# A change to a kernel

A Trainium2 kernel in raw Bass. Each change is traced through the code before it is run; then its result is given, and at the end why.

## The inputs

From the reference program:

~~~python
D_MODEL = 2048
BATCH = 1
SEQ = 256
DEPTH = 2
GRID_W = 64
CTX_LEN = 256
D_MLSTM = D_MODEL // 2
N_MLSTM_HEADS = 4
MLSTM_HEAD_DIM = D_MLSTM // N_MLSTM_HEADS
MLSTM_CHUNK = 64
QK_CONV = 3
N_DIR = 2
D_POOL = D_MODEL - D_MLSTM
POOL_WINDOWS = (2, 4, 8, 16)
N_POOL_GROUPS = len(POOL_WINDOWS)
POOL_GROUP_DIM = D_POOL // N_POOL_GROUPS
N_GATE = 2 * N_DIR * N_MLSTM_HEADS
N_IN_EVEN = 5 * D_MLSTM + N_GATE + 2 * D_POOL
EVEN_SPLITS = (D_MLSTM, 2 * D_MLSTM, 3 * D_MLSTM, 4 * D_MLSTM, 5 * D_MLSTM,
               5 * D_MLSTM + N_GATE, 5 * D_MLSTM + N_GATE + D_POOL)
D_SGU = D_MODEL
N_SGU_HEADS = 8
SGU_HEAD_DIM = D_SGU // N_SGU_HEADS
SGU_CHUNK = 128
N_IN_ODD = 3 * D_SGU
N_EVEN = (DEPTH + 1) // 2
N_ODD = DEPTH // 2
DEEPNORM_ALPHA = (2.0 * DEPTH) ** 0.25
DEEPNORM_BETA = (8.0 * DEPTH) ** -0.25
LN_EPS = 1e-5
DEPTH_2 = 1
N_MEM = 256
RET_HEADS = 8
RET_QK_DIM = 128
RET_V_DIM = 256
D_RET_QK = RET_HEADS * RET_QK_DIM
D_RET_V = RET_HEADS * RET_V_DIM
def setup_inputs(seed=0):
    out = dict(first_inputs(seed))
    for name, value in second_inputs(seed + 1).items():
        if name != "x":
            out[name + "_2"] = value
    return out
def setup_inputs(seed=0):
    import zlib
    import numpy as np
    out = dict(_drawn_inputs(seed))
    spreads = {}
    factors = {'ctx': 5.785,
     'c_ctx': 3.019,
     'ada_b': 4.972,
     'conv_qk': 4.685,
     'b_igate': 200.0,
     'b_fgate': 2.854,
     'mh_norm_g': 8.0,
     'pool_scale': 8.0,
     'sgu_ln_g': 8.0,
     'sgu_ln_b': 8.0,
     'b_sp': 7.042,
     'norm_mix_w_2': 7.474,
     'ret_gn_w_2': 8.0,
     'rnn_conv_b_2': 8.0,
     'rg_b_a_2': 38.954,
     'rg_b_x_2': 29.124,
     'norm_xa_w_2': 8.0,
     'norm_mem_w_2': 8.0,
     'norm_ffn_w_2': 19.94,
     'ffn_conv_b_2': 39.084,
     'final_norm_w_2': 20.14}
    for name, (base, spread) in spreads.items():
        noise = np.random.default_rng([zlib.crc32(name.encode()), seed]).standard_normal(out[name].shape)
        drawn = base * np.exp(spread * noise) if base else spread * noise
        out[name] = __import__('jax').numpy.asarray(drawn.astype(out[name].dtype))
    for name, factor in factors.items():
        out[name] = (out[name] * factor).astype(out[name].dtype)
    return out
~~~

## The kernel

This version passes the check below. Parts that the changes do not touch are left out, as marked.

~~~python
from contextlib import ExitStack
import numpy as np
import concourse.bass as bass
import concourse.mybir as mybir
F32 = mybir.dt.float32
F32R = mybir.dt.float32r
I32 = mybir.dt.int32
ALU = mybir.AluOpType
ACT = mybir.ActivationFunctionType
AX = mybir.AxisListType.X
P = 128
T = 256
D = 2048
DC = D // P
NCOL = 512
KU = 2
UNIT = KU * NCOL
RING = 4
# ... lines 19 to 24 left out
XA_H, XA_D = 4, 512
FF = 5632
FC = FF // P
ALPHA = float((2.0 * 2) ** 0.25)
LN_EPS, GN_EPS, RMS_EPS = 1e-5, 1e-5, 1e-6
# ... lines 30 to 36 stand in the diff
MOD_CHUNKS = 64
VA = MLSTM_D + 1
# ... lines 39 to 50 left out
for _name, _n in PARAM_COLUMNS:
    COL[_name] = _at
# ... lines 53 to 74 stand in the diff
        self.n = len(self.kinds)
# ... lines 76 to 82 stand in the diff
    Stage("lat_v", "w_v", "T", 1),
    Stage("lat_q", "w_q", "F", 1, act=1, dve=1),
    Stage("lat_o", "w_o", "T", 1, act=1, dve=1),
    Stage("pool_u", "w_pool_u", "T", 1, act=1),
    Stage("mlstm_z", "w_mlstm_z", "F", 1, act=2, dve=1, ready=1),
# ... lines 88 to 115 left out
for _s in STAGES:
    _s.u0, _s.g0, _s.f0 = _u, _g, _f
    _s.ready = int(_s.ready)
    _u += _s.total
    _g += _s.groups * _s.iters
    _f += _s.groups * _s.iters if _s.mode == "F" else 0
    _a += _s.act * _s.iters
    _d += _s.dve * _s.iters
    ACT_DONE[_s.name], DVE_DONE[_s.name] = _a, _d
STAGE = {_s.name: _s for _s in STAGES}
# ... lines 126 to 143 stand in the diff
          "lat_q": spread(16, 11), "lat_o": spread(16, 12), "pool_u": spread(16, 9), "mlstm_z": spread(16, 13),
          "pool_z": spread(16, 10), "even_out": range(0, 16, 2), "sgu_u": spread(32, 18), "sgu_z": spread(26, 14)}
MOD_PLACE = {}
for _s in STAGES:
    for _j in MOD_AT.get(_s.name, ()):
        MOD_PLACE[_s.name, _j] = len(MOD_PLACE)
assert len(MOD_PLACE) == 2 * MOD_CHUNKS
MOD_AHEAD = 5
# ... lines 152 to 168 stand in the diff
ROW_SUM_AT = 20
MIX_SUMS_AT = 13
# ... lines 171 to 175 left out
MOD_ISSUE = {}
_order = [(_s.name, _j) for _s in STAGES for _j in range(_s.n if _s.iters == 1 else 0)]
# ... lines 178 to 184 stand in the diff
    ("rglru", 16, 36, 16), ("xa_norm", 1, 1, 0), ("attention", 12, 12, 8),
    ("ffn_norm", 1, 1, 0), ("final", 1, 1, 4),
]
BEFORE, AFTER = {}, {}
# ... lines 189 to 192 left out
    AFTER[_name] = dict(_c)
# ... lines 194 to 222 left out
class Steps:
    def __init__(self, eng, own, sems):
        self.eng, self.own, self.sems, self.at, self.n = eng, own, sems, 0, 0
    def wait(self, **need):
        for k, n in need.items():
            self.eng.wait_ge(self.sems[k], BEFORE[SECTIONS[self.at][0]][k] + n)
    def done(self, instruction):
        instruction.then_inc(self.sems[self.own], 1)
        self.n += 1
    def end(self, name):
        assert SECTIONS[self.at][0] == name, (name, SECTIONS[self.at])
        before, after = BEFORE[name][self.own], AFTER[name][self.own]
        assert self.n == after - before, (name, self.own, self.n, after - before)
        self.n = 0
        self.at += 1
class Count:
    def __init__(self):
        self.v, self.i, self.step = 0, None, 0
    def add(self, n=1):
# ... lines 242 to 246 left out
    before = [c.v for c, _ in counts]
# ... lines 248 to 257 left out
class Half:
    def __init__(self, pair, k):
        self.pair, self.k = pair, k
# ... lines 261 to 263 left out
def build(nc, t):
    ctx = ExitStack()
    with ctx:
        at = [-(-nc.sbuf_base // 64) * 64]
        def place(name, shape, dt, offset):
            return nc.alloc_sbuf_tensor_at(name, shape, dt, offset=offset)
# ... lines 270 to 274 left out
        raw = sb("raw", [P, RING, KU, NCOL])
        w_hi = sb("w_hi", [P, RING, KU, NCOL], F32R)
        w_lo = sb("w_lo", [P, RING, KU, NCOL], F32R)
# ... lines 278 to 283 left out
        def wk(name, shape, offset, dt=F32):
            assert offset + int(np.prod(shape[1:])) * 4 <= 88 * 1024, name
            return place(name, shape, dt, work + offset)
# ... lines 287 to 296 stand in the diff
        small = wk("small", [4, 4], 17 * K)
        distance = wk("distance", [P, 4, T], 18 * K)
# ... lines 299 to 301 left out
        b_hi, b_lo = Half(b_pair, 0), Half(b_pair, 1)
# ... lines 303 to 343 left out
        assert a_pair_at + 2 * FC * T * 4 == work + 56 * K
        h_hi, h_lo = Half(h_pair, 0), Half(h_pair, 1)
        y_out = wk("y_out", [P, DC, T], 56 * K)
# ... lines 347 to 353 stand in the diff
        ident = sb("ident", [P, P])
        ones = sb("ones", [P, P])
        pick = sb("pick", [4, 4, P])
        mod = sb("mod", [P, 96, 2])
# ... lines 358 to 365 left out
        rg_w = place("rg_w", [P, DC, 2, P], F32, cond_wide_at)
        ratio_last = place("ratio_last", [P, DC // 2, T], F32, cond_wide_at)
        assert (D + MOD_RING * KU * NCOL) * 4 >= DC * 2 * P * 4 and ratio_last.shape[1] * T == DC * P
        stats = sb("stats", [P, 16, 6])
# ... lines 370 to 375 stand in the diff
        assert at[0] <= nc.sbuf_usable_end, (at[0], nc.sbuf_usable_end)
        acc = ctx.enter_context(nc.psum_tensor("acc", [P, 4, NCOL], F32))
        msc = ctx.enter_context(nc.psum_tensor("msc", [P, 4, NCOL], F32))
# ... lines 379 to 385 left out
        def col(name, c):
            return prm[:, bass.ds(COL[name] + c, 1)]
# ... lines 388 to 393 left out
        def sem(name):
            return ctx.enter_context(nc.semaphore(name))
# ... lines 396 to 401 stand in the diff
        wide_in, wide_set = sem("wide_in"), sem("wide_set")
        chunks_high = sem("chunks_high")
        act_done, dve_done, pair_ready = sem("act_done"), sem("dve_done"), sem("pair_ready")
        consts_in, params_in, x_in, cond_in = sem("consts_in"), sem("params_in"), sem("x_in"), sem("cond_in")
        mem_in = [sem(f"mem_in{q}") for q in range(4)]
        ctx_in, again_in, pool_in, sgu_in = sem("ctx_in"), sem("again_in"), sem("pool_in"), sem("sgu_in")
        ret_in, rg_in, xa_in, mask_in = sem("ret_in"), sem("rg_in"), sem("xa_in"), sem("mask_in")
        kv_stored = [sem("kv_stored0"), sem("kv_stored1")]
        y_stored = sem("y_stored")
        pe_step, act_step, dve_step = sem("pe_step"), sem("act_step"), sem("dve_step")
        step_sems = dict(pe=pe_step, act=act_step, dve=dve_step)
        eps_set = sem("eps_set")
        gate_rows = sem("gate_rows")
# ... lines 415 to 422 left out
        def loaded(stage, j, i=0):
            place = ring_place(stage, j)
            return raw_landed[place % RING], i * (stage.n // RING * 16) + 16 * (place // RING + 1)
        @block.sync
        def _(sp):
            nc.sync.dma_start(cond[:], t["cond"]).then_inc(cond_in, 16)
            def load_mod(stage, j):
                for n in MOD_ISSUE.get((stage.name, j), ()):
                    if n >= MOD_RING:
                        sp.wait_ge(mod_summed, n - MOD_RING + 1)
                    nc.sync.dma_start(mod_raw[:, n % MOD_RING], t["w_mod"][n]).then_inc(mod_landed[n % MOD_RING], 16)
            def load_mem():
# ... lines 435 to 459 stand in the diff
                        u = stage.u0 + j
                        if stage.name == "ctx_k" and j == 2:
                            sp.wait_ge(pe_step, AFTER["mod"]["pe"])
                            nc.sync.dma_start(cond_wide[:], t["cond_row"].partition_broadcast(P)).then_inc(wide_in, 16)
                        if stage.name == "ctx_k" and j == 12:
                            sp.wait_ge(pair_ready, PAIR["ctx"])
                            nc.sync.dma_start(x[:], t["x"]).then_inc(x_in, 16)
                        if stage.name == "even_out" and j == 10:
                            sp.wait_ge(dve_done, DVE_DONE["pool_z"])
                            nc.sync.dma_start(mem[:], t["mem"]).then_inc(again_in, 16)
                        if stage.name == "odd_out" and j == 10:
                            sp.wait_ge(pe_step, AFTER["sgu_mix"]["pe"])
                            nc.sync.dma_start(mem[:], t["mem"]).then_inc(again_in, 16)
                        if stage.iters == 1:
                            load_mod(stage, j)
                        if stage.name == "rnn_x" and j == 2 * RING:
                            sp.wait_ge(mod_summed, 2 * MOD_CHUNKS)
                            nc.sync.dma_start(rg_w[:], t["rg_w"]).then_inc(rg_in, 16)
                        if stage.name == "mix_out" and j == 10:
                            sp.wait_ge(dve_done, DVE_DONE["rnn_proj"])
                            sp.wait_ge(kv_stored[0], 16 * 5)
                            sp.wait_ge(kv_stored[1], 16 * 5)
                            nc.sync.dma_start(flat(xa_kf), t["mem_k"]).then_inc(xa_in, 16)
                            nc.sync.dma_start(flat(xa_vt), t["mem_v"]).then_inc(xa_in, 16)
                        sp.wait_ge(lo_done, i * stage.n + (u + 1))
# ... lines 485 to 491 left out
            for stage in STAGES:
                if stage.name == "lat_o":
                    sp.wait_ge(unit_used, used(STAGE["lat_v"]))
# ... lines 495 to 497 left out
                if stage.name == "pool_u":
                    sp.wait_ge(pe_step, AFTER["mlstm"]["pe"])
                    nc.sync.dma_start(pool_w[:], t["pool_w"]).then_inc(pool_in, 16)
                if stage.name == "sgu_v":
                    sp.wait_ge(pe_step, AFTER["pool"]["pe"])
                    nc.sync.dma_start(w_sp[:], t["w_sp"]).then_inc(sgu_in, 16)
                    nc.sync.dma_start(b_sp[:], t["b_sp"]).then_inc(sgu_in, 16)
# ... lines 505 to 511 stand in the diff
            for q in range(4):
                sp.wait_ge(dve_step, BEFORE["final"]["dve"] + q + 1)
                nc.sync.dma_start(t["out"][:, 4 * q:4 * q + 4, :], y_out[:, 4 * q:4 * q + 4, :]).then_inc(y_stored, 16)
            sp.wait_ge(y_stored, 4 * 16)
        @block.tensor
        def _(pe):
            steps = Steps(pe, "pe", step_sems)
            pe.sem_inc(unit_used, RING)
            pe.sem_inc(acc_free, 2)
            pe.sem_inc(ada_free, 3)
            def run(name, pair, ready, batch=0, between=None, side=None):
                stage = STAGE[name]
                for i in rounds(pe, stage.iters):
                    if not batch:
                        pe.wait_ge(pair_ready, ready)
                    for j, (kind, g, k, ends) in enumerate(stage.kinds):
                        u = stage.u0 + j
                        slot = u % RING
# ... lines 530 to 548 stand in the diff
                            pe.wait_ge(lo_done, u + 1 + RING)
                            w_h = w_hi[:, slot].rearrange("p a b -> p (a b)")
                            w_l = w_lo[:, slot].rearrange("p a b -> p (a b)")
                            for c in range(UNIT // P):
                                kc = UNIT // P * k + c
# ... lines 554 to 557 left out
                            mm.then_inc(unit_used, 1)
# ... lines 559 to 561 left out
                        if first:
                            pe.wait_ge(acc_free, i * stage.groups + (stage.g0 + g + 1))
                        chunks = 2 * KU if stage.mode == "F" else KU
                        if batch and g == 0 and (chunks * k % batch == 0 or chunks > batch):
                            pe.wait_ge(pair_ready, ready + (chunks * k + max(chunks, batch)) // batch)
                        pe.wait_ge(lo_done, i * stage.n + (u + 1 + RING))
                        w_h = w_hi[:, slot].rearrange("p a b -> p (a b)")
                        w_l = w_lo[:, slot].rearrange("p a b -> p (a b)")
                        for c in range(chunks):
                            kc = chunks * k + c
                            begin, end = first and c == 0, last and c == chunks - 1
# ... lines 573 to 589 left out
                        mm.then_inc(unit_used, 1)
# ... lines 591 to 595 left out
            def sums_of(stage, with_mean=False):
                for q in range(4):
                    pe.wait_ge(dve_done, DVE_DONE[stage] - STAGE[stage].dve * STAGE[stage].iters // 4 * (3 - q))
                    if with_mean:
                        pe.matmul(msc[:, 1, 0:T], ones[:], buf_c[:, q, :], start=(q == 0), stop=(q == 3))
                    mm = pe.matmul(msc[:, 0, 0:T], ones[:], buf_b[:, q, :], start=(q == 0), stop=(q == 3))
# ... lines 602 to 632 stand in the diff
                    for tt in range(2):
                        mm = pe.transpose(msc[:, 0, 8 * r + 4 * tt:8 * r + 4 * tt + 4],
                                          rows[:, first + r, tt * P:(tt + 1) * P], ident[0:4, 0:4])
# ... lines 636 to 695 left out
            for r in range(8):
# ... lines 697 to 699 left out
                else:
                    pe.wait_ge(acc_free, STAGE["lat_o"].g0 + 2)
# ... lines 702 to 855 left out
            def rg_gates(first):
                def side(j):
# ... lines 858 to 860 left out
                    if c == 0:
                        pe.wait_ge(rg_in, 16)
                        pe.wait_ge(dve_done, DVE_DONE["rnn_x"])
                        pe.wait_ge(act_step, AFTER["retention"]["act"])
                        pe.wait_ge(pair_ready, PAIR["ret_proj"])
# ... lines 866 to 885 left out
            def attention(first):
                def side(j):
# ... lines 888 to 907 left out
                    if step == 2:
                        steps.wait(act=3 * h + 2)
                        if h:
                            pe.wait_ge(pair_ready, PAIR["xa"] + h)
# ... lines 912 to 925 left out
            for h in range(8):
                pe.wait_ge(dve_done, DVE_DONE["ffn_down"] - 2 * (7 - h))
                mm = pe.matmul(msc[:, 0, 0:T], ones[:], (buf_c if h % 2 else buf_b)[:, h // 2, :], start=(h == 0), stop=(h == 7))
            steps.done(mm)
# ... lines 930 to 938 stand in the diff
            rests = []
            first, stop = window or (0, stage.n)
            for j in range(first, stop):
                kind, g, _, ends = stage.kinds[j % stage.n]
# ... lines 943 to 956 left out
        def walk_stage(eng, stage, split, epilogues, side, *counts):
            if stage is LAST:
                for i in range(stage.iters):
                    walk(stage, i, split, epilogues, i == stage.iters - 1)
            elif stage.name == "ffn_up":
                walk(stage, 0, split, epilogues, window=(0, 1))
                for i in rounds(eng, stage.iters - 1, *counts):
                    walk(stage, i, split, epilogues, window=(1, stage.n + 1))
                walk(stage, stage.iters - 1, split, epilogues, window=(1, stage.n))
            else:
                for i in rounds(eng, stage.iters, *counts):
                    walk(stage, i, split, epilogues, side=side, early=bool(side))
        @block.scalar
        def _(act):
            steps = Steps(act, "act", step_sems)
            done, dve = Count(), Count()
            def split(stage, i, j):
                u = stage.u0 + j
                slot = u % RING
                source, landed, value = raw_of(stage, i, j)
                act.wait_ge(landed, value)
                act.wait_ge(unit_used, i * stage.n + (u + 1))
                nc.scalar.copy(w_hi[:, slot], source).then_inc(hi_done, 1)
# ... lines 980 to 982 left out
            def forget_exp(i, g, n_used):
                def rest():
                    steps.wait(dve=1)
                    steps.done(nc.scalar.activation(gate_tmp[64:P, 2, :], gate_tmp[64:P, 1, :], ACT.Exp, scale=-1.0))
# ... lines 987 to 995 stand in the diff
                    if stage.mode == "T":
# ... lines 997 to 999 left out
                    nc.scalar.copy(halves_b[:], low_part(stage, g)).then_inc(part_copied, 1)
                    def whole():
# ... lines 1002 to 1008 stand in the diff
                def group(i, g):
# ... lines 1010 to 1059 left out
                if q == 7:
                    steps.end(name)
# ... lines 1062 to 1088 stand in the diff
                    steps.end("mod")
                if j >= CTX_AT:
                    if j == CTX_AT:
                        act.wait_ge(dve_step, AFTER["mod"]["dve"])
                        act.wait_ge(ctx_in, 16)
                    high(j - CTX_AT, 0)
            def store_keys(i, g):
                slot = g % 2
                act.wait_ge(dve_done, dve.add())
                nc.scalar.dma_start(t["mem_k"][:, g * (4 * T):(g + 1) * (4 * T)], kv_stage[:, slot, :]).then_inc(kv_stored[slot], 16)
                ran(act.nop())
            def store_values(name):
                def group(i, g):
                    n, first = KV_GROUP[name] + g, bank(STAGE[name], g)
                    slot, out = n % 2, n - 4
                    act.wait_ge(kv_stored[slot], 16 * (1 + n // 2))
# ... lines 1105 to 1109 left out
                    nc.scalar.dma_start(t["mem_v"].rearrange("p (t n) -> p t n", t=2)[:, :, out * NCOL:(out + 1) * NCOL],
                                        kv_stage[:, slot, :].rearrange("p (t n) -> p t n", t=2)).then_inc(kv_stored[slot], 16)
# ... lines 1112 to 1139 left out
            def wide_and_last(j):
                if j == 0:
                    high(7, 0)
                if j == 4:
                    act.wait_ge(wide_in, 16)
                    nc.scalar.activation(cond_wide[:], cond_wide[:], ACT.Silu).then_inc(wide_set, 1)
            def last_keys(name):
                act.wait_ge(dve_done, DVE_DONE[name])
                nc.scalar.activation(kf[:, 4:8, :].rearrange("p a b -> p (a b)"), flat(buf_b), ACT.Silu).then_inc(act_done, 1)
            run("ctx_k", conv_silu(kf, last_later=True), side=wide_and_last)
            def key_tokens(j):
# ... lines 1151 to 1164 left out
                if j > 8:
                    act.wait_ge(unit_used, RING + STAGE["ctx_v"].u0 + j)
# ... lines 1167 to 1170 left out
            def first_states(j):
                if j == 0:
                    act.wait_ge(unit_used, used(STAGE["ctx_v"]))
# ... lines 1174 to 1192 left out
            def mlstm_exps(r):
# ... lines 1194 to 1196 left out
                for j in range(2):
                    mm = nc.scalar.activation(weight[:, first + j, :], distance[:, first + j, :], ACT.Exp,
                                              bias=columns[:, (4 + d) * 2 + j, h:h + 1])
# ... lines 1200 to 1216 left out
            nc.scalar.activation(qf[:, 4:8, :].rearrange("p a b -> p (a b)"), flat(buf_b), ACT.Silu).then_inc(act_done, 1)
# ... lines 1218 to 1222 left out
            act.wait_ge(dve_step, AFTER["mlstm"]["dve"])
# ... lines 1224 to 1386 left out
            def rg_gates(first):
                def side(j):
# ... lines 1389 to 1397 left out
                    steps.done(nc.scalar.activation(buf_b[:, 2 + c % 2, :], msc[:, c % 2, T:2 * T], ACT.Tanh,
                                                    bias=lam[:, 2, c:c + 1], scale=0.5))
# ... lines 1400 to 1431 left out
            def attention(first):
                def side(j):
                    h, step = head_at(first + j)
                    if step == 0:
                        steps.wait(dve=2 * h + 1)
                        for tt in range(2):
                            mm = nc.scalar.activation(prob[:, tt, :], msc[:, 0, tt * T:(tt + 1) * T], ACT.Exp,
                                                      bias=soft[:, 2 + tt:3 + tt], scale=XA_D ** -0.5,
# ... lines 1440 to 1490 left out
        def _(pool):
            for n, section in enumerate(("ctx_gates", "lat_exp")):
                pool.wait_ge(dve_step, BEFORE[section]["dve"] + 2)
# ... lines 1494 to 1517 left out
        def _(dve):
# ... lines 1519 to 1521 left out
            def split(stage, i, j):
                u = stage.u0 + j
                slot = u % RING
                dve.wait_ge(hi_done, i * stage.n + (u + 1))
                source, _, _ = raw_of(stage, i, j)
                vec.tensor_tensor(w_lo[:, slot], source, w_hi[:, slot].bitcast(F32), ALU.subtract).then_inc(lo_done, 1)
# ... lines 1528 to 1548 left out
            def gates_out(i, g, n_used):
                return lambda: make_gates(n_used)
            def make_gates(n_used):
                dve.wait_ge(unit_used, n_used)
# ... lines 1553 to 1562 left out
            def run(name, group, between=None, side=None, dest=None, scale=None, by_half=False):
                stage = STAGE[name]
                def finish(i, g, n_used):
# ... lines 1566 to 1575 left out
                    dve.wait_ge(part_copied, i * stage.groups + (stage.f0 + g + 1))
# ... lines 1577 to 1586 left out
                    return whole if g % 2 or scale or by_half else None
                def aside(j):
# ... lines 1589 to 1595 stand in the diff
            def none(n=1):
                def group(i, g):
# ... lines 1598 to 1617 left out
            def pair_step(hi, lo, make, q, name, before=None):
                if 2 <= q < 10:
                    p = q - 2
                    steps.wait(act=p + 1)
                    vec.tensor_tensor(lo[:, 2 * p:2 * p + 2, :], buf_a[:, 2 * (p % 2):2 * (p % 2) + 2, :],
                                      hi[:, 2 * p:2 * p + 2, :].bitcast(F32), ALU.subtract).then_inc(pair_ready, 1)
# ... lines 1624 to 1658 left out
                dve.drain()
            dve.sem_inc(lo_done, RING)
# ... lines 1661 to 1689 stand in the diff
                if j == MEM_TAKE_AT:
                    steps.wait(pe=2)
                    vec.tensor_copy(mem_scale, msc[:, 0, 0:2 * P:P])
                    steps.end("mem_norm")
                if j == MOD_TURN:
                    steps.wait(pe=1)
                    make_mod()
                    steps.done(dve.drain())
                    steps.end("mod")
# ... lines 1699 to 1718 left out
            def keys_out(i, g):
                if g % 2 == 0:
                    dve.wait_ge(kv_stored[g // 2 % 2], 16 * (1 + g // 4))
# ... lines 1722 to 1734 stand in the diff
                dve.drain()
            def modulated(q, slab, which, n):
                for c in range(2 * q, 2 * q + 2):
                    vec.tensor_scalar(buf_a[:, 2 * (q % 2) + c % 2, :], slab[:, c, :], mod[:, 16 + c, which:which + 1],
# ... lines 1739 to 1984 left out
                    mm = vec.scalar_tensor_tensor(lo[:, c, :], mem[:, c, :], col("norm_mem", c), hi[:, c, :].bitcast(F32),
                                                  ALU.mult, ALU.subtract)
# ... lines 1987 to 2362 left out
def lay_out(i):
    const = constants()
    bias = spread_heads(np.concatenate([i["b_igate"][0].reshape(1, -1), i["b_fgate"][0].reshape(1, -1)], axis=1)).T
# ... lines 2366 to 2391 left out
    gate = spread_heads(w[:, 5 * n_m:5 * n_m + 16])
# ... lines 2393 to 2398 left out
    for name, first in (("w_sgu_u", 0), ("w_sgu_v", D), ("w_sgu_z", 2 * D)):
# ... lines 2400 to 2404 left out
    first = 0
# ... lines 2406 to 2417 left out
def kernel(**inputs):
# ... lines 2419 to 2426 left out
    t["mem_k"] = nc.dram_tensor("mem_k", (P, DC * T), F32).ap()
# ... lines 2428 to 2432 left out
~~~

## The check

Each version is built for the chip and then run in the instruction-level simulator with its race detector on. The run must end, and the outputs must be finite and agree with the reference within bounds. A version can fail by a data race, a semaphore race, a deadlock, NaN or inf, wrong values, a read of memory that it has not written, or a refusal by the build. The simulator fills memory that was never written with NaN and refuses most reads of bytes that still belong to an earlier tile.

## Change 1, to the kernel above

~~~diff
--- before.py
+++ after.py
@@ -30,7 +30,7 @@
 GATE_UNITS = DC * P // UNIT
 ADA_GROUPS = 8
 ADA_UNITS = ADA_GROUPS * DC // KU
-ADA_FIRST = 6
+ADA_TILES = 4
 ADA_RING = 4
 ADA_OVER = 22
 MOD_RING = 2
@@ -53,22 +53,14 @@
     _at += _n
 N_PARAM = _at
 class Stage:
-    def __init__(self, name, weights, mode, iters, group_units=DC // KU, groups=2, ada=None, gate=False, act=1, dve=0, ready=0, first_unit=0):
+    def __init__(self, name, weights, mode, iters, group_units=DC // KU, groups=2, gate=False, act=1, dve=0, ready=0, first_unit=0):
         self.name, self.weights, self.mode, self.iters, self.first_unit = name, weights, mode, iters, first_unit
         self.act, self.dve, self.ready = act * groups, dve * groups, ready * groups
         if mode == "F":
             groups, group_units = 2 * groups, group_units // 2
-        self.group_units, self.groups, self.ada, self.gate = group_units, groups, ada, gate
+        self.group_units, self.groups, self.gate = group_units, groups, gate
         self.n_w = groups * group_units
         self.kinds = [("w", *divmod(n, group_units), (n + 1) % group_units == 0) for n in range(self.n_w)]
-        if ada:
-            a = [("a", *divmod(n, DC // KU), (n + 1) % (DC // KU) == 0) for n in range(*ada)]
-            first = ADA_FIRST if ada[0] == 0 else 0
-            mixed, a = a[:first], a[first:]
-            for n, w in enumerate(self.kinds):
-                begin, end = (-(-min(m, ADA_OVER) * len(a) // ADA_OVER) for m in (n, n + 1))
-                mixed += [w] + a[begin:end]
-            self.kinds = mixed
         if gate:
             at = self.kinds.index(("w", 0, 3, True)) + 1
             self.kinds[at:at] = [("x", 0, k, k == GATE_UNITS - 1) for k in range(GATE_UNITS)]
@@ -76,7 +68,7 @@
         self.total = self.n * iters
         assert iters == 1 or self.n % RING == 0
 STAGES = [
-    Stage("mem_k", "w_xa_k", "F", 1, groups=4, ada=(0, ADA_UNITS), dve=1),
+    Stage("mem_k", "w_xa_k", "F", 1, groups=4, dve=1),
     Stage("ctx_k", "w_k", "F", 1, gate=True, act=1, dve=1),
     Stage("ctx_v", "w_v", "T", 1),
     Stage("lat_k", "w_k", "F", 1, gate=True, act=1, dve=1),
@@ -126,18 +118,16 @@
 LAST = STAGES[-1]
 MODE_OF = {_s.weights: _s.mode for _s in STAGES}
 AHEAD = {_s.name: STAGES[min(_n + 1, len(STAGES) - 1)] for _n, _s in enumerate(STAGES)}
-PLACE = {"w": [], "a": []}
-for _s in STAGES[:1]:
-    for _j, _kind in enumerate(_s.kinds):
-        PLACE[_kind[0]].append((_s.name, _j))
-UNIT_OF = {kind: [STAGE[name].u0 + j for name, j in PLACE[kind]] for kind in PLACE}
-assert len(PLACE["a"]) == ADA_UNITS and ADA_UNITS % RING == 0
+ADA_PAIRS = ADA_UNITS // 2
+ADA_AT = {j: range(j * ADA_PAIRS // ADA_OVER, (j + 1) * ADA_PAIRS // ADA_OVER) for j in range(ADA_OVER)}
+GROUP_PAIRS = DC // ADA_TILES
+ADA_LAST = {g: next(j for j in ADA_AT if GROUP_PAIRS * (g + 1) - 1 in ADA_AT[j]) for g in range(ADA_GROUPS)}
 def unit_at(stage, j):
     if stage.iters == 1 and j >= stage.n:
         return AHEAD[stage.name], j - stage.n
     return stage, j
 def ring_place(stage, j):
-    return PLACE["w"].index((stage.name, j)) if stage.ada else stage.u0 + j - ADA_UNITS
+    return stage.u0 + j
 def spread(n, k):
     return [(2 * m + 1) * n // (2 * k) for m in range(k)]
 MOD_AT = {"ctx_k": (13, 16), "ctx_v": spread(16, 9), "lat_k": spread(18, 13), "lat_v": spread(16, 9),
@@ -152,17 +142,22 @@
 CTX_AT = STAGE["mem_k"].n - 7
 MOD_TURN = CTX_AT - 2
 LAM_AT = 8
-CTX_LOAD_AT = 84
-MEM_SQUARE_AT = {2: 0, 5: 1, 8: 2, 11: 3}
-MEM_SUM_AT = {7: 0, 10: 1, 13: 2, 15: 3}
-MEM_ROOT_AT, MEM_SCALE_AT, MEM_TURN_AT, MEM_TAKE_AT = 16, 17, 22, 27
+CTX_LOAD_AT = 21
+MEM_SUM_AT = 2
+MEM_ROOT_AT, MEM_SCALE_AT, MEM_TURN_AT, MEM_TAKE_AT = 3, 3, 6, 8
+MOD_ROWS_AT = {}
+for _g, _j in ADA_LAST.items():
+    MOD_ROWS_AT.setdefault(max(_j, 1), []).append(_g)
+MOD_SUM_AT = {}
+for _j, _gs in MOD_ROWS_AT.items():
+    MOD_SUM_AT.setdefault(min(max(_j + 2, MEM_TURN_AT + 1), CTX_AT - 2), []).extend(_gs)
 TURN_KEYS_AT = (6, 8)
 CTX_ROWS_AT = 6
 EXP_AT = 9
 COLUMNS_AT = 11
 LATE_KEYS_AT = 2
 STATES_AT = 9
-assert all(kind[0] == "w" for kind in STAGE["mem_k"].kinds[MOD_TURN - 1:])
+assert max(MOD_ROWS_AT) < MOD_TURN
 KV_GROUP = {"mem_k": 0, "mem_va": 4, "mem_vb": 5}
 MEM_AT = [12 + 2 * q for q in range(8)]
 LN_AT = 3
@@ -178,7 +173,7 @@
 for _place, _n in MOD_PLACE.items():
     MOD_ISSUE.setdefault(_order[_order.index(_place) + MOD_AHEAD], []).append(_n)
 SECTIONS = [
-    ("cond", 0, 2, 2), ("mem_pair", 0, 4, 0), ("mem_norm", 2, 5, 1), ("mod", 1, 0, 1),
+    ("cond", 0, 1, 1), ("mem_pair", 0, 4, 0), ("mem_norm", 2, 5, 2), ("mod", 1, 0, 1),
     ("ctx_gates", 3, 4, 3), ("first_keys", 0, 0, 4), ("lat_exp", 0, 1, 2), ("states", 8, 8, 4), ("lat_gates", 1, 1, 2),
     ("mlstm", 24, 16, 24), ("mh_norm", 2, 3, 2), ("pool", 4, 4, 0), ("ln0", 1, 1, 1), ("sgu_pair", 0, 8, 8),
     ("sgu_mix", 5, 2, 6), ("angles", 0, 1, 2), ("lam", 0, 1, 1), ("ln1", 1, 1, 1), ("mix_norm", 1, 5, 8), ("mix_pair", 0, 8, 8), ("retention", 20, 13, 10),
@@ -287,10 +282,9 @@
         K = 1024
         mem = wk("mem", [P, DC, T], 32 * K)
         ada_raw = wk("ada_raw", [P, ADA_RING, KU, NCOL], 48 * K)
-        cond_pair = wk("cond_pair", [P, DC, P], 80 * K, F32R)
+        cond_tile = wk("cond_tile", [P, DC, P // ADA_TILES], 80 * K)
         kv_stage = wk("kv_stage", [P, 2, 2 * NCOL], 72 * K)
         cond = wk("cond", [P, DC, 2], 64 * K)
-        cond_silu = wk("cond_silu", [P, DC, 2], 64 * K + 128)
         rows = wk("rows", [4, 16, T], 0)
         gate_tmp = wk("gate_tmp", [P, 5, T], 40 * K - 128)
         columns = wk("columns", [P, 16, 4], 16 * K)
@@ -347,7 +341,7 @@
         cond_wide_at = at[0]
         cond_wide = sb("cond_wide", [P, D])
         mod_raw = sb("mod_raw", [P, MOD_RING, KU * NCOL])
-        mod_rows = place("mod_rows", [4, 32 * P], F32, cond_wide_at)
+        mod_rows = place("mod_rows", [P, 32 * P], F32, cond_wide_at)
         assert at[0] - cond_wide_at >= 32 * P * 4
         mod_sums = sb("mod_sums", [P, MOD_CHUNKS, 2])
         prm = sb("prm", [P, N_PARAM])
@@ -370,6 +364,7 @@
         moments = sb("moments", [P, 16, 2])
         tiny = sb("tiny", [P, 24])
         mem_scale = tiny[:, 22:24]
+        mod_pick = tiny[:, 16:18]
         lam = sb("lam", [P, 4, 16])
         lam_tmp = sb("lam_tmp", [P, 16])
         both_affine = sb("both_affine", [P, 2, 16])
@@ -396,6 +391,7 @@
         raw_landed = [sem(f"raw_landed{i}") for i in range(RING)]
         hi_done, lo_done, unit_used = sem("hi_done"), sem("lo_done"), sem("unit_used")
         acc_free, ada_free, part_copied = sem("acc_free"), sem("ada_free"), sem("part_copied")
+        ada_used = sem("ada_used")
         ada_landed = [sem(f"ada_landed{i}") for i in range(ADA_RING)]
         mod_landed = [sem(f"mod_landed{i}") for i in range(MOD_RING)]
         mod_summed, mod_ready = sem("mod_summed"), sem("mod_ready")
@@ -435,25 +431,28 @@
                 nc.sync.dma_start(prm[:], t["params"]).then_inc(params_in, 16)
                 for q in range(4):
                     nc.sync.dma_start(mem[:, 4 * q:4 * q + 4, :], t["mem"][:, 4 * q:4 * q + 4, :]).then_inc(mem_in[q], 16)
+            def load_constants():
                 nc.sync.dma_start(ident[:], t["ident"]).then_inc(consts_in, 16)
                 nc.sync.dma_start(ones[:], t["ones"]).then_inc(consts_in, 16)
                 nc.sync.dma_start(pick[:], t["pick"]).then_inc(consts_in, 16)
             def load_first(stage):
+                load_mem()
                 for j, (kind, g, k, _) in enumerate(stage.kinds):
-                    if stage.name == "mem_k" and j == ADA_RING:
-                        load_mem()
                     if j == CTX_LOAD_AT:
                         sp.wait_ge(pe_step, BEFORE["mem_norm"]["pe"] + 1)
                         nc.sync.dma_start(x[:], t["ctx"]).then_inc(ctx_in, 16)
-                    n = PLACE[kind].index((stage.name, j))
-                    if n >= RING:
-                        sp.wait_ge(lo_done, RING + UNIT_OF[kind][n - RING] + 1)
-                    if kind == "a":
-                        nc.sync.dma_start(ada_raw[:, n % ADA_RING].rearrange("p a b -> p (a b)"),
-                                          t["w_ada"][n]).then_inc(ada_landed[n % ADA_RING], 16)
-                    else:
-                        nc.sync.dma_start(raw[:, n % RING].rearrange("p a b -> p (a b)"),
-                                          t[stage.weights][stage.group_units * g + k]).then_inc(raw_landed[n % RING], 16)
+                    if j >= RING:
+                        sp.wait_ge(lo_done, j + 1)
+                    nc.sync.dma_start(raw[:, j % RING].rearrange("p a b -> p (a b)"),
+                                      t[stage.weights][stage.group_units * g + k]).then_inc(raw_landed[j % RING], 16)
+                    if j == 0:
+                        load_constants()
+                    for pair in ADA_AT.get(j, ()):
+                        for n in (2 * pair, 2 * pair + 1):
+                            if n >= ADA_RING:
+                                sp.wait_ge(ada_used, (n - ADA_RING) // 2 + 1)
+                            nc.sync.dma_start(ada_raw[:, n % ADA_RING].rearrange("p a b -> p (a b)"),
+                                              t["w_ada"][n]).then_inc(ada_landed[n % ADA_RING], 16)
             def load(stage):
                 for i in rounds(sp, stage.iters):
                     for j, (kind, g, k, _) in enumerate(stage.kinds):
@@ -505,7 +504,7 @@
                 if stage.name == "ret_k":
                     sp.wait_ge(dve_step, AFTER["angles"]["dve"])
                     nc.sync.dma_start(decay[:], t["decay"]).then_inc(ret_in, 16)
-                if stage.ada:
+                if stage is STAGES[0]:
                     load_first(stage)
                 else:
                     load(stage)
@@ -530,19 +529,6 @@
                         first, last = k == 0, ends
                         if side:
                             side(j)
-                        if kind == "a":
-                            ada_bank = 1 + g % 3
-                            if first:
-                                pe.wait_ge(ada_free, g + 1)
-                            pe.wait_ge(lo_done, i * stage.n + (u + 1 + RING))
-                            for c in range(KU):
-                                kc = KU * k + c
-                                pe.matmul(msc[:, ada_bank, :], cond_pair[:, kc, :], w_hi[:, slot, c, :],
-                                          start=(first and c == 0), stop=False)
-                                mm = pe.matmul(msc[:, ada_bank, :], cond_pair[:, kc, :], w_lo[:, slot, c, :],
-                                               start=False, stop=(last and c == KU - 1))
-                            mm.then_inc(unit_used, 1)
-                            continue
                         if kind == "x":
                             if first:
                                 pe.wait_ge(ada_free, 3 + ADA_GROUPS)
@@ -602,31 +588,47 @@
                 steps.done(mm)
             def two_chunks(first, c, tt):
                 return msc[:, first + c // 2, (c % 2) * T + tt * P:(c % 2) * T + (tt + 1) * P]
-            steps.wait(dve=2)
+            steps.wait(dve=1)
             steps.end("cond")
             steps.end("mem_pair")
+            def modulation(pair):
+                g, quarter = divmod(pair, GROUP_PAIRS)
+                if quarter == 0:
+                    pe.wait_ge(ada_free, g + 1)
+                if pair == 0:
+                    pe.wait_ge(act_step, AFTER["cond"]["act"])
+                for n in (2 * pair, 2 * pair + 1):
+                    pe.wait_ge(ada_landed[n % ADA_RING], 16 * (n // ADA_RING + 1))
+                for tile in range(ADA_TILES):
+                    n, c = 2 * pair + tile // KU, tile % KU
+                    rows = slice(tile * (P // ADA_TILES), (tile + 1) * (P // ADA_TILES))
+                    mm = pe.matmul(msc[rows, 1 + g % 3, :], cond_tile[:, ADA_TILES * quarter + tile, :],
+                                   ada_raw[:, n % ADA_RING, c, :], start=(quarter == 0), stop=(quarter == GROUP_PAIRS - 1))
+                mm.then_inc(ada_used, 1)
             def mem_sums(j):
-                if j in MEM_SUM_AT:
-                    q = MEM_SUM_AT[j]
-                    if q == 0:
-                        pe.wait_ge(consts_in, 48)
-                    steps.wait(act=q + 1)
-                    for c in range(4 * q, 4 * q + 4):
-                        mm = pe.matmul(msc[:, 0, 0:T], ones[:], x[:, c, :], start=(c == 0), stop=(c == DC - 1))
-                    if q == 3:
-                        steps.done(mm)
+                for pair in ADA_AT.get(j, ()):
+                    modulation(pair)
+                if j == MEM_SUM_AT:
+                    pe.wait_ge(consts_in, 48)
+                    for q in range(4):
+                        steps.wait(act=q + 1)
+                        for c in range(4 * q, 4 * q + 4):
+                            mm = pe.matmul(msc[:, 0, 0:T], ones[:], x[:, c, :], start=(c == 0), stop=(c == DC - 1))
+                    steps.done(mm)
                 if j == MEM_TURN_AT:
-                    steps.wait(dve=1)
+                    steps.wait(dve=2)
                     for tt in range(2):
                         mm = pe.transpose(msc[:, 0, tt * P:(tt + 1) * P], token_scale[:, tt * P:(tt + 1) * P], ident[:])
                     steps.done(mm)
                     steps.end("mem_norm")
-                if j == MOD_TURN:
-                    pe.wait_ge(ada_free, 3 + ADA_GROUPS)
-                    for c in range(32):
-                        mm = pe.transpose(msc[:, 0, 4 * c:4 * c + 4], mod_rows[:, c * P:(c + 1) * P], ident[0:4, 0:4])
-                    steps.done(mm)
-                    steps.end("mod")
+                for g in MOD_SUM_AT.get(j, ()):
+                    pe.wait_ge(ada_free, 3 + g + 1)
+                    for c in range(4 * g, 4 * g + 4):
+                        mm = pe.matmul(msc[:, 0, T + 2 * c:T + 2 * c + 2], mod_rows[:, c * P:(c + 1) * P], mod_pick,
+                                       start=True, stop=True)
+                    if g == ADA_GROUPS - 1:
+                        steps.done(mm)
+                        steps.end("mod")
             run("mem_k", b_pair, 0, batch=2, side=mem_sums)
             def row_columns(first, n):
                 for r in range(n):
@@ -930,9 +932,6 @@
             steps.end("final")
         def raw_of(stage, i, j):
             stage, j = unit_at(stage, j)
-            if stage.ada and stage.kinds[j][0] == "a":
-                n = PLACE["a"].index((stage.name, j))
-                return ada_raw[:, n % ADA_RING], ada_landed[n % ADA_RING], 16 * (n // ADA_RING + 1)
             place = ring_place(stage, j)
             return raw[:, place % RING], raw_landed[place % RING], i * (stage.n // RING * 16) + 16 * (place // RING + 1)
         def walk(stage, i, split, epilogues, last=False, side=None, window=None, early=False):
@@ -987,9 +986,6 @@
                 return rest
             def run(name, group, side=None, by_half=False):
                 stage = STAGE[name]
-                def rows_out(i, g, n_used):
-                    act.wait_ge(unit_used, n_used)
-                    nc.scalar.copy(mod_rows[:, g * NCOL:(g + 1) * NCOL], msc[0:4, 1 + g % 3, :]).then_inc(ada_free, 1)
                 def finish(i, g, n_used):
                     act.wait_ge(unit_used, n_used)
                     act.wait_ge(acc_free, i * stage.groups + (stage.g0 + g + 2))
@@ -1002,7 +998,7 @@
                         act.wait_ge(acc_free, i * stage.groups + (stage.g0 + g + 3))
                         return group(i, g if by_half else g // 2)
                     return whole if (g % 2 or by_half) and group else None
-                walk_stage(act, stage, split, {"w": finish, "a": rows_out, "x": forget_exp}, side,
+                walk_stage(act, stage, split, {"w": finish, "x": forget_exp}, side,
                            (done, stage.act), (dve, stage.dve))
             both = flat(buf_a)
             def on_buffer(func, scale=1.0):
@@ -1062,27 +1058,29 @@
             act.sem_inc(kv_stored[0], 16)
             act.sem_inc(kv_stored[1], 16)
             act.wait_ge(cond_in, 16)
-            steps.done(nc.scalar.activation(cond_silu[:], cond[:], ACT.Silu))
-            act.drain()
             steps.wait(dve=1)
-            steps.done(nc.scalar.copy(cond_pair[:, :, 0:4:2], cond_silu[:]))
+            steps.done(nc.scalar.activation(cond_tile[:, :, 0:2], cond[:], ACT.Silu))
             steps.end("cond")
+            def mem_squares(q):
+                steps.done(nc.scalar.activation(x[:, 4 * q:4 * q + 4, :].rearrange("p a b -> p (a b)"),
+                                                mem[:, 4 * q:4 * q + 4, :].rearrange("p a b -> p (a b)"), ACT.Square))
+            act.wait_ge(params_in, 16)
+            for q in range(4):
+                act.wait_ge(mem_in[q], 16)
+                for c in range(4 * q, 4 * q + 4):
+                    mm = nc.scalar.activation(b_hi[:, c, :], mem[:, c, :], ACT.Copy, scale=col("norm_mem", c))
+                steps.done(mm)
+            steps.end("mem_pair")
             for j in range(RING):
                 split(STAGES[0], 0, j)
+                if j >= 1:
+                    mem_squares(j - 1)
             def mem_chunks(j):
-                for q in (range(3) if j == 0 else range(3, 4) if j == 1 else ()):
-                    if q == 0:
-                        act.wait_ge(params_in, 16)
-                    act.wait_ge(mem_in[q], 16)
-                    for c in range(4 * q, 4 * q + 4):
-                        mm = nc.scalar.activation(b_hi[:, c, :], mem[:, c, :], ACT.Copy, scale=col("norm_mem", c))
-                    steps.done(mm)
-                    if q == 3:
-                        steps.end("mem_pair")
-                if j in MEM_SQUARE_AT:
-                    q = MEM_SQUARE_AT[j]
-                    steps.done(nc.scalar.activation(x[:, 4 * q:4 * q + 4, :].rearrange("p a b -> p (a b)"),
-                                                    mem[:, 4 * q:4 * q + 4, :].rearrange("p a b -> p (a b)"), ACT.Square))
+                if j == 0:
+                    mem_squares(3)
+                for g in MOD_ROWS_AT.get(j, ()):
+                    act.wait_ge(ada_used, GROUP_PAIRS * (g + 1))
+                    nc.scalar.copy(mod_rows[:, g * NCOL:(g + 1) * NCOL], msc[:, 1 + g % 3, :]).then_inc(ada_free, 1)
                 if j == MEM_ROOT_AT:
                     act.wait_ge(eps_set, 1)
                     rms("mem_norm", token_scale)
@@ -1589,7 +1587,7 @@
                     if side:
                         side(j)
                     mod_sum(stage, j)
-                walk_stage(dve, stage, split, {"w": finish, "a": lambda i, g, n: None, "x": gates_out},
+                walk_stage(dve, stage, split, {"w": finish, "x": gates_out},
                            aside if stage.iters == 1 else side, (done, stage.dve), (act_at, stage.act))
             def wait_act(n=1):
                 dve.wait_ge(act_done, act_at.add(n))
@@ -1661,29 +1659,27 @@
             vec.memset(tiny[:, 20:21], LN_EPS)
             vec.memset(tiny[:, 21:22], RMS_EPS)
             dve.drain().then_inc(eps_set, 1)
-            steps.done(vec.memset(cond_pair[:].bitcast(F32), 0.0))
-            steps.wait(act=2)
-            steps.done(vec.tensor_tensor(cond_pair[:, :, 1:4:2], cond_silu[:], cond_pair[:, :, 0:4:2].bitcast(F32),
-                                         ALU.subtract))
+            steps.done(vec.memset(cond_tile[:], 0.0))
             steps.end("cond")
+            dve.wait_ge(params_in, 16)
+            for q in range(4):
+                dve.wait_ge(mem_in[q], 16)
+                steps.wait(act=q + 1)
+                for c in range(4 * q, 4 * q + 4):
+                    mm = vec.scalar_tensor_tensor(b_lo[:, c, :], mem[:, c, :], col("norm_mem", c), b_hi[:, c, :].bitcast(F32),
+                                                  ALU.mult, ALU.subtract)
+                    if c % 2:
+                        mm.then_inc(pair_ready, 1)
+            steps.end("mem_pair")
             for j in range(RING):
                 split(STAGES[0], 0, j)
             def low(hi, lo, q):
                 vec.tensor_tensor(lo[:, 2 * q:2 * q + 2, :], buf_a[:, 2 * (q % 2):2 * (q % 2) + 2, :],
                                   hi[:, 2 * q:2 * q + 2, :].bitcast(F32), ALU.subtract).then_inc(pair_ready, 1)
             def mem_chunks(j):
-                for q in (range(3) if j == 0 else range(3, 4) if j == 2 else ()):
-                    if q == 0:
-                        dve.wait_ge(params_in, 16)
-                    dve.wait_ge(mem_in[q], 16)
-                    steps.wait(act=q + 1)
-                    for c in range(4 * q, 4 * q + 4):
-                        mm = vec.scalar_tensor_tensor(b_lo[:, c, :], mem[:, c, :], col("norm_mem", c), b_hi[:, c, :].bitcast(F32),
-                                                      ALU.mult, ALU.subtract)
-                        if c % 2:
-                            mm.then_inc(pair_ready, 1)
-                    if q == 3:
-                        steps.end("mem_pair")
+                if j == 1:
+                    dve.wait_ge(consts_in, 48)
+                    steps.done(vec.tensor_reduce(mod_pick, ident[:].rearrange("p (t n) -> p n t", t=ADA_TILES)[:, 0:2, :], AX, ALU.add))
                 if j == MEM_SCALE_AT:
                     steps.wait(act=5)
                     steps.done(vec.reciprocal(token_scale[:], token_scale[:]))
@@ -1722,13 +1718,9 @@
                 return kv_stage[:, g // 2 % 2, :].rearrange("p (a b) -> p a b", a=4)[:, 2 * (g % 2):2 * (g % 2) + 2, :]
             def make_mod():
                 part = mod[:, 0:32, :]
-                rows4 = msc[:, 0, 0:128].rearrange("p (c n) -> p c n", n=4)
-                vec.tensor_copy(part, rows4[:, :, 0:4:2])
-                dve.drain()
-                vec.tensor_tensor(part, part, rows4[:, :, 1:4:2], ALU.add)
-                dve.drain()
                 bias = prm[:, COL["ada_b"]:COL["ada_b"] + 32]
-                vec.tensor_tensor(part, part, bias.unsqueeze(2).to_broadcast([P, 32, 2]), ALU.add)
+                vec.tensor_tensor(part, msc[:, 0, T:T + 64].rearrange("p (c n) -> p c n", n=2),
+                                  bias.unsqueeze(2).to_broadcast([P, 32, 2]), ALU.add)
                 dve.drain()
                 scale = mod[:, 16:32, :]
                 vec.tensor_scalar(scale, scale, 1.0, None, ALU.add)
~~~

### Trace

1. Hunks in order.
- Constants: `ADA_FIRST` goes, `ADA_TILES = 4` comes; `Stage` loses `ada`, so `mem_k` has 4×2 groups of 4 units, n = 32.
- New tables `ADA_AT`, `GROUP_PAIRS` = 4, `ADA_LAST`, `MOD_ROWS_AT`, `MOD_SUM_AT`; `ring_place` = `u0 + j`; `CTX_LOAD_AT` 21, `MEM_SUM_AT` 2, root 3, scale 3, turn 6, take 8.
- Sections: cond (0,1,1), mem_norm (pe 2, act 5, dve 2).
- SBUF: `cond_tile` [128,16,32] fp32, `mod_rows` on 128 partitions, `mod_pick = tiny[:, 16:18]`; semaphore `ada_used`.
- SP: new load order, `ada_raw` ring gated on `ada_used`.
- PE: `modulation` into `msc` banks 1..3; pick matmuls into bank 0, columns 256..319.
- ACT, DVE: cond, mem_pair, squares moved; `mod_rows` copies; `mod_pick` reduce; shorter `make_mod`.

2. Tables. `ADA_UNITS` = 64, pairs = 32, spread over j = 0..21 by `j*32//22`: j0 {0}, j1 {1}, j2 {2,3}, j5 {7}, j21 {30,31}. `ADA_LAST`: g0..g7 at j = 2, 5, 8, 10, 13, 16, 19, 21. `CTX_AT` = 25, `MOD_TURN` = 23; the assert 21 < 23 holds. `MOD_SUM_AT`: g0, g1 at 7, then 10, 12, 15, 18, 21, and g7 at 23. `steps.end("mod")` comes after `mem_norm` ends at j = 6.

3. Section counts. cond: act 1 (Silu), dve 1 (memset). mem_pair: act 4. mem_norm act: four squares plus `rms` = 5; dve: reduce plus reciprocal = 2; pe: sums plus transposes = 2. mod: pe 1, dve 1. All agree with the table.

4. `cond_tile`. DVE memsets it, ACT `steps.wait(dve=1)` then writes columns 0:2, PE waits `act_step` at `AFTER["cond"]["act"]` on pair 0. Written under its name before the first read. Size 16×32×4 = 2 KiB at 80K, inside 88K.

5. `ada_raw` ring. Unit n = 4 (pair 2) overwrites slot 0, read by pair 0, and waits `ada_used >= 1`; n = 63 waits `(59//2)+1` = 30, pair 29, which holds unit 59, the slot's last user. The increment sits on the last of four matmuls; the Trainium skill, "TensorE: Matmul & The Clock Gate", states that matmuls complete in program order, so one increment covers all four. PE waits `ada_landed` at `16*(n//4+1)`; one DMA per slot is in flight. Index: unit 2·pair + tile//2, chunk tile%2, gives kc = 4·quarter + tile, matching the `cond_tile` index.

6. Tiled matmuls. Outputs are `msc[32t:32t+32]`, each with `start=(quarter == 0)`: four column tiles in four quadrants of one bank, whose written-bits are independent. N = 512 fp32 is one bank; both operands are fp32 and start at partition 0. Bank reuse: g = 3 returns to bank 1 and waits `ada_free >= 4`, the initial 3 plus the copy of g0. The ACT copy of g waits `ada_used >= 4(g+1)` and reads all 128 partitions, all written. Is an output at partition 96 legal? The column position is taken from the output's start at 0/32/64/96, which fits.

7. `mod_pick`. `ident` viewed as p n t, t = 4, n in 0:2, summed over t gives 1 where p%32 equals n. It waits `consts_in` 48. PE reads it from j = 7, after `steps.wait(dve=2)` at j = 6. Whether `tiny[:, 16:18]` is used in `rms` or elsewhere during `mem_k` is left out. The layout c·2+n in columns 256..319 matches `make_mod`'s view.

8. Can the waits cycle? SP at j = 2 waits `ada_used >= 1` before loading raw unit 3. PE pair 0 needs the Silu and `ada_landed`, both earlier. SP then waits `ada_used >= 2` for pair 3; PE pair 1 is in side(1), after unit 0, which needs `pair_ready`, `lo_done >= 5` and ACT `split(0)`. These need `mem`, `prm` and raw 0, all issued before. ACT `split(1)`, `split(2)` need raw 1 and 2, issued before the j = 2 waits. PE side(2) waits squares 0..3; square 2 follows `split(3)`, needing raw 3, issued after `ada_used >= 2`, already met. Square 3 is in ACT side(0); lines 943 to 956, which order side and look-ahead split, are left out. Even with split of unit 4 first, it needs `unit_used >= 5` (met by unit 0) and raw 4, issued after pair 4's wait `ada_used >= 3`; pair 2 runs before the sums in side(2). No cycle appears there. At j = 21 SP waits for the sums before loading `ctx` into `x`, long met.

9. Bank 0 of `msc`, accesses in `mem_k`:
- j = 2, PE sums into columns 0:256; ACT `rms` reads at its j = 3.
- j = 6, PE transposes, after `dve=2`, which follows `act=5`. Ordered.
- DVE at j = 8: `steps.wait(pe=2)` then `vec.tensor_copy(mem_scale, msc[:, 0, 0:2 * P:P])`, with no increment on it.
- PE at j = 7: g0 and g1 write `msc[:, 0, 256:272]`, waiting only on `ada_free`.
- DVE `make_mod` after `pe=1` of mod. Ordered.

10. Is the DVE copy ordered against the j = 7 matmuls? PE side(7) has waited `ada_free >= 4, 5` (ACT copies at j = 2, 5, which wait only on `ada_used`) and, in unit 6, `lo_done >= 11`, the split of unit 6. DVE reaches side(8) while splitting look-ahead units around 11 or 12, so nothing PE has waited on follows the copy. In the other direction DVE waits `pe_step` 2, raised by the j = 6 transposes, before the j = 7 matmuls. `hi_done` could carry an order: ACT's split of unit u waits `unit_used >= u+1`, that is PE unit u−4 finished. Unit 11's split implies unit 7 finished, hence side(7) finished. If the look-ahead is `RING` units, as the prologue of four splits implies, DVE has split unit 11 before side(8), and the j = 7 writes come before the copy.

11. The next write is g2 at PE side(10). PE has waited `lo_done >= 14` in unit 9, the split of unit 9 only, which DVE issued near j = 5. It also waits `ada_free >= 6`, ACT's copy at j = 8, after ACT's split of unit 11 or 12; that split waits on PE and DMA, not on DVE side(8). Raw unit 12 landing needs `lo_done >= 13`, unit 8. At the group start j = 8 PE waits `acc_free >= 3`, from the epilogue of group 0, and unit 9 adds none. The DVE copy at side(8) follows split 11 or 12; the first PE wait on a later DVE increment is `lo_done` for unit 12 or 13, after side(10). So the DVE read of columns 0 and 128 and the PE write of columns 272..279 are unordered in one bank on all quadrants. The Trainium skill, "PSUM — Partial Sum Buffer", states that two engines on one bank and quadrant collide even at disjoint columns. The earlier code wrote bank 0 again only at `MOD_TURN`, far past the take. The `start=True` clears bits only, so data would survive.

12. Weighing. Counts, indices and ring waits close. One fault stands: step 11, an unordered DVE read and PE write in `msc` bank 0, present in the printed waits on every schedule, though an edge in the unseen `walk` lines could close it. The forecast is a PSUM bank conflict reported as a data race; a pass comes second.

Verdict before the run: it fails with a data race (chance of passing: 40 in 100).

### Result

The version failed with a data race.

~~~text
PsumBankConflict: PSUM bank conflict (core 0): PE WRITE(msc) and the earlier DVE READ(msc) both use PSUM bank 4, partitions 0-31, and nothing orders them: the earlier instruction is DVE instruction #38 and engine PE is only synchronized with DVE instructions through #37.
Prior Instruction I-21794 : DVE TensorCopy wait:S[pe_step]>=2 out=[dt.float32@tiny_126_set+22:[[24, 128], [1, 2]]] in=[dt.float32@msc_set:[[2048, 128], [128, 2]]] 
Current Instruction I-3444 :  PE Matmult wait:S[ada_free]>=6 out=[dt.float32@msc_set+272:[[2048, 128], [1, 2]]] in=[dt.float32@tiny_126_set+16:[[24, 128], [1, 2]], dt.float32@mod_rows_107_set+1024:[[4096, 128], [1, 128]]] start_tensor_calc=True stop_tensor_calc=True tile_size=(128, 128) tile_position=(0, 0) 
~~~

## Trying a fix

Step 11 found this: the `+272` output waiting `ada_free` >= 6 is g2 at j = 10, and DVE #38 is the copy into `mem_scale`. A repair must count that copy and make PE wait; waiting at j = 7 risks the cycle implied by step 10, so g0 and g1 move too.

~~~diff
--- before.py
+++ after.py
@@ -151,5 +151,5 @@
 MOD_SUM_AT = {}
 for _j, _gs in MOD_ROWS_AT.items():
-    MOD_SUM_AT.setdefault(min(max(_j + 2, MEM_TURN_AT + 1), CTX_AT - 2), []).extend(_gs)
+    MOD_SUM_AT.setdefault(min(max(_j + 2, MEM_TAKE_AT + 2), CTX_AT - 2), []).extend(_gs)
 TURN_KEYS_AT = (6, 8)
 CTX_ROWS_AT = 6
@@ -174,5 +174,5 @@
     MOD_ISSUE.setdefault(_order[_order.index(_place) + MOD_AHEAD], []).append(_n)
 SECTIONS = [
-    ("cond", 0, 1, 1), ("mem_pair", 0, 4, 0), ("mem_norm", 2, 5, 2), ("mod", 1, 0, 1),
+    ("cond", 0, 1, 1), ("mem_pair", 0, 4, 0), ("mem_norm", 2, 5, 3), ("mod", 1, 0, 1),
     ("ctx_gates", 3, 4, 3), ("first_keys", 0, 0, 4), ("lat_exp", 0, 1, 2), ("states", 8, 8, 4), ("lat_gates", 1, 1, 2),
     ("mlstm", 24, 16, 24), ("mh_norm", 2, 3, 2), ("pool", 4, 4, 0), ("ln0", 1, 1, 1), ("sgu_pair", 0, 8, 8),
@@ -623,4 +623,5 @@
                     steps.end("mem_norm")
                 for g in MOD_SUM_AT.get(j, ()):
+                    steps.wait(dve=0)
                     pe.wait_ge(ada_free, 3 + g + 1)
                     for c in range(4 * g, 4 * g + 4):
@@ -1686,5 +1687,5 @@
                 if j == MEM_TAKE_AT:
                     steps.wait(pe=2)
-                    vec.tensor_copy(mem_scale, msc[:, 0, 0:2 * P:P])
+                    steps.done(vec.tensor_copy(mem_scale, msc[:, 0, 0:2 * P:P]))
                     steps.end("mem_norm")
                 if j == MOD_TURN:
~~~

`mem_norm` now has three DVE increments, so `steps.wait(dve=0)` in PE's `mod` section includes the copy. g0, g1 and g2 now write at j = 10, after it. The failing run had already executed the copy before g2's matmul there, so the wait should not deadlock. The extra increment follows `pe_step` 2, hence PE's `dve=2` wait, so that wait stays safe. The main risk is a second fault in left-out lines, such as another use of `tiny[:, 16:18]`. Chance of passing: 80 in 100.

The patched version passed the check.

The pass confirms that the counted copy and PE's wait close the reported pair; the patched version was not run on a chip. It cures the fault. It gives up g0's and g1's place at j = 7, before the copy. No run tested that move alone, and the cycle feared at j = 7 rests on the left-out `walk` lines. Another place would be a wait at g2 alone, with step 10's likely order for g0 and g1. Counting the copy was not the only possible repair: writes placed behind a PE wait on a later DVE increment, as before the change, would be ordered after it too.

## Why change 1 failed

The rule is in the Trainium skill, "PSUM — Partial Sum Buffer": two engines on one bank and quadrant collide even at disjoint columns. Before the change the next PE write to that bank came at `MOD_TURN` (87, take at 27), behind `lo_done` waits on much later DVE splits.

On a chip an overlap in time would raise `PSUM_COLLISION`, status 1004, and could corrupt `mem_scale` (not run).

The trace in hindsight. Step 11 decided it, and the message bears out its pair of accesses. Steps 8, 10 and 11 rested on the left-out `walk` lines, and step 7 on unseen uses of `tiny[:, 16:18]`, in which the passing patched version showed no fault. The first result settles step 12's doubt: no unseen edge orders the pair. The first report is g2, not g0 or g1, which fits step 10's view that the j = 7 writes precede the copy. PE's order reaches DVE #37, likely further than the waits step 11 listed, yet one instruction short.

To carry over. When a change adds matmul writes to a PSUM bank and quadrant that another engine reads or writes, even at other columns, list each such access and find what orders it against the write: for example a PE wait, direct or through another engine's wait, on an increment of that access or of a later compute instruction of its engine (not a bare `nop`), or, where the write comes first, a wait of that engine that covers the write. An access with no increment of its own may be protected only by waits on later increments, which a moved write may no longer follow.
